# A change to a kernel

A Trainium2 kernel in raw Bass. Each change is traced through the code before it is run; then its result is given, and at the end why.

## The inputs

From the reference program:

~~~python
D_MODEL = 1024
BATCH = 1
SEQ = 512
DEPTH = 1
HEAD_DIM = 64
ATTN_HEADS = 8
ATTN_KV_HEADS = 2
ATTN_GROUP = ATTN_HEADS // ATTN_KV_HEADS
RET_HEADS = 8
ATTN_WIDTH = ATTN_HEADS * HEAD_DIM
KV_WIDTH = ATTN_KV_HEADS * HEAD_DIM
RET_WIDTH = RET_HEADS * HEAD_DIM
MIX_WIDTH = ATTN_WIDTH + RET_WIDTH
IN_PROJ = ATTN_WIDTH + 2 * KV_WIDTH + 4 * RET_WIDTH
WINDOW = 128
BLOCK = 128
RET_CHUNK = 128
ROPE_THETA = 10000.0
D_FF = -(-8 * D_MODEL // (3 * 256)) * 256
EPS = 1e-6
NEG_INF = -1e30
D_FF_2 = 2816
MLSTM_HEADS = 4
MLSTM_DQK = 128
MLSTM_DV = 256
MLSTM_CHUNK = 64
CONV_WIDTH = 4
FOX_HEADS = 16
FOX_DH = 64
FOX_BLOCK = 128
N_MOD = 9
MLSTM_QK = MLSTM_HEADS * MLSTM_DQK
MLSTM_V = MLSTM_HEADS * MLSTM_DV
FOX_W = FOX_HEADS * FOX_DH
MIX_SPLITS = (MLSTM_QK, MLSTM_QK, MLSTM_V, MLSTM_V, MLSTM_HEADS, MLSTM_HEADS, FOX_W, FOX_W, FOX_W, FOX_HEADS, D_MODEL, D_MODEL)
MIX_WIDTH_2 = 2 * MLSTM_QK + 2 * MLSTM_V + 2 * MLSTM_HEADS + 3 * FOX_W + FOX_HEADS + 2 * D_MODEL
def setup_inputs(seed=0):
    out = dict(first_inputs(seed))
    for name, value in second_inputs(seed + 1).items():
        if name != "x":
            out[name + "_2"] = value
    return out
def setup_inputs(seed=0):
    import zlib
    import numpy as np
    out = dict(_drawn_inputs(seed))
    spreads = {}
    factors = {'attn_norm_w': 2.814,
     'q_norm_w': 8.0,
     'k_norm_w': 8.0,
     'attn_sink': 8.0,
     'ret_norm_w': 6.735,
     'ffn_norm_w': 4.19,
     'b_ada_2': 4.579,
     'ffn1_norm_g_2': 8.0,
     'mix_norm_g_2': 8.0,
     'conv_b_2': 64.0,
     'mlstm_norm_g_2': 64.0,
     'fox_q_norm_g_2': 8.0,
     'fox_k_norm_g_2': 8.0,
     'ffn2_norm_g_2': 8.0,
     'conv_w_2': 8.0}
    for name, (base, spread) in spreads.items():
        noise = np.random.default_rng([zlib.crc32(name.encode()), seed]).standard_normal(out[name].shape)
        drawn = base * np.exp(spread * noise) if base else spread * noise
        out[name] = __import__('jax').numpy.asarray(drawn.astype(out[name].dtype))
    for name, factor in factors.items():
        out[name] = (out[name] * factor).astype(out[name].dtype)
    return out
~~~

## The kernel

This version passes the check below. Parts that the changes do not touch are left out, as marked.

~~~python
from contextlib import ExitStack
import numpy as np
import concourse.bass as bass
from concourse import mybir
F32 = mybir.dt.float32
F32R = mybir.dt.float32r
BF16 = mybir.dt.bfloat16
ALU = mybir.AluOpType
ACT = mybir.ActivationFunctionType
AX = mybir.AxisListType
P = 128
S = 512
D = 1024
KC = D // P
NB = S // P
DH = 64
# ... lines 17 to 23 left out
AH = 8
# ... lines 25 to 46 left out
for _name, _count in (("attn_norm", KC), ("ffn_norm", KC), ("ffn1_norm", KC), ("mix_norm", KC), ("ffn2_norm", KC),
                      ("q_norm", 1), ("k_norm", 1), ("ret_norm", RH // 2), ("sink", AH), ("decay_f", RH),
# ... lines 49 to 54 left out
PRIMED = ("act_lo", "ada_acc", "evac0", "evac1", "f_qk", "m_conv", "m_nMd", "m_out", "m_qk", "m_turned", "m_values",
          "m_weighted", "m_gated", "m_normed", "m_y", "mg", "mg_lo", "norm_sum", "probs_scaled", "rope_out", "row_split", "ssum",
          "w_lo", "x_lo", "y_lo", "yb_lo", "z_lo")
def build(nc, x_in, cols_in, const_in, rel_in, w_in, wd_in, ada_in, c_in, gates_in, out):
    ctx = ExitStack()
    with ctx:
# ... lines 61 to 63 left out
        def sem(name):
            if name not in sems:
                sems[name] = ctx.enter_context(nc.semaphore(name))
            return sems[name]
        def primed(count):
            return count + 1
# ... lines 70 to 79 left out
        ident = sb("ident", [P, P])
        ones = sb("ones", [P, P])
        blk = sb("blk", [P, P])
        identb = sb("identb", [P, P], BF16)
        ge = sb("ge", [P, P])
        geb = sb("geb", [P, P], BF16)
        leb = sb("leb", [P, P], BF16)
# ... lines 87 to 122 left out
        qall = sb("qall", [P, AH // 2, S], F32, abs_)
# ... lines 124 to 131 left out
        prob = sb("prob", [P, 2, S], F32, abs_)
# ... lines 133 to 135 left out
        kf = sb("kf", [P, S], F32, abs_)
# ... lines 137 to 194 left out
        mix.close()
        bank = [ctx.enter_context(nc.psum_tensor(f"bank{i}", [P, S], F32)) for i in range(8)]
        proj = bank[0:2]
        def c1(name, i=0, rows=slice(0, P)):
            if isinstance(i, int):
                return col[rows, COL[name] + i:COL[name] + i + 1]
            return col[rows, bass.ds(i + COL[name], 1)]
        def chunk(t, m):
            flat = t[:].rearrange("p c s -> p (c s)") if len(t.shape) == 3 else t
            return flat[:, m * S:m * S + S] if isinstance(m, int) else flat[:, bass.ds(m * S, S)]
        BESIDE = (((0, 0, 7),), ((0, 7, 8), (1, 0, 3), 0, (1, 3, 5)), ((1, 5, 8), (2, 0, 2), 1, (2, 2, 3)), ((2, 3, 6), 2, (2, 6, 8)))
        RET_BESIDE = (((0, 0, 8),), ((1, 0, 6),), ((1, 6, 8), (2, 0, 4)), ((2, 4, 8),))
        QT = 1 + AH // 2
        def keys(b):
            return max(0, b - 1), min(NB - 1, b + 1)
        def halves(e):
            return slice(e * DH, e * DH + DH), slice(DH - e * DH, P - e * DH)
# ... lines 212 to 217 stand in the diff
            if c < KC - 1:
                return "z_used", (r - 1) * (KC - 1) + c + 1
            return ("gates", 1) if r == 3 else ("mm_done", SLAB[FIRST[r]] + 2)
        block = ctx.enter_context(nc.Block())
        @block.sync
        def _(sp):
            for name in PRIMED:
                sp.sem_inc(sem(name), 1)
            def load(n, s, src, width):
                if not isinstance(n, int) or n >= 2:
                    sp.wait_ge(sem("w_lo"), primed(n - 1))
                sp.dma_start(raw[:, s, 0:width], src).then_inc(sem(f"raw_in{s}"), 16)
            def downs_before(n0):
                return sum(N_DOWN for d in ("down0", "down1", "down2") if SLAB[d] < n0)
            def load_wide(i, per, n0, k):
                n = n0 - downs_before(n0) + k
                src = w_in[n] if i is None else w_in[bass.ds(i * per + n, 1)].rearrange("a p n -> (a p) n")
# ... lines 235 to 255 left out
            for dst, at, n in ((blk, P, P), (rot, 2 * P, P), (sin, 5 * P + S, S), (cos, 5 * P, S), (ident, 0, P), (ge, 3 * P, P),
                               (leconst, 4 * P, P)):
                sp.dma_start(dst[:], const_in[:, at:at + n]).then_inc(sem("const_in"), 16)
# ... lines 259 to 297 left out
        def _(pool):
            def low_loop(n0, count, width):
                with pool.Fori(0, count // 2) as i:
                    for s in range(2):
                        pool.wait_ge(sem("w_hi"), i * 2 + (n0 + s + 1))
                        nc.gpsimd.tensor_tensor(wlo[:, s, 0:width], raw[:, s, 0:width], whi[:, s, 0:width].bitcast(F32),
# ... lines 304 to 328 left out
        def _(pe):
            def slab(n, s, b, uses, ih, il, chunks, first=True, last=True, ready=None, part=None):
# ... lines 331 to 335 left out
                for j in range(lo, hi):
# ... lines 337 to 339 left out
                    W = slice(j * P, j * P + P)
                    for a, (w, v) in enumerate(((whi, ih), (whi, il), (wlo, ih))):
                        mm = nc.tensor.matmul(proj[b][:], w[:, s, W], v[:, k, :], start=first and j == 0 and a == 0,
                                              stop=last and j == len(chunks) - 1 and a == 2, skip_group_check=True)
                if hi == len(chunks):
                    mm.then_inc(sem("mm_done"), 1)
# ... lines 346 to 348 left out
            def norm_sum(r):
                pe.wait_ge(sem("ssum"), primed((KC - 1) * (r + 1)))
                nc.tensor.matmul(bank[6][:], ones[:], ssum[:], start=True, stop=False, skip_group_check=True)
            def norm_sum_last(r):
                pe.wait_ge(sem("sq"), KC * (r + 1))
                nc.tensor.matmul(bank[6][:], ones[:], sqn[:, (KC - 1) % 2, :], start=False, stop=True,
                                 skip_group_check=True).then_inc(sem("norm_sum"), 1)
            def unscaled(r, hi, lo, dst, at, j, done, rows=P):
                for k in range(KC):
# ... lines 358 to 365 left out
                    if r > 1:
                        for a, w in enumerate((hi, lo)):
                            nc.tensor.matmul(bank[5][0:rows, at:at + 2], w(k), shs[:, r - 2, k, :], start=k == 0 and a == 0,
                                             stop=k == KC - 1 and a == 1, skip_group_check=True)
                    for a, (w, v) in enumerate(((hi, xh), (hi, xl), (lo, xh))):
                        mm = nc.tensor.matmul(dst, w(k), v[:, k, :], start=k == 0 and a == 0, stop=k == KC - 1 and a == 2,
                                              skip_group_check=True)
                    if k == KC - 1:
                        mm.then_inc(sem(done), 1)
                    elif j == 1:
                        mm.then_inc(sem("z_used"), 1)
            def unscaled_slab(r, s, dst, at, j):
                pe.wait_ge(sem("w_lo"), primed(SLAB[FIRST[r]] + s + 1))
                unscaled(r, lambda k: whi[:, s, k * P:(k + 1) * P], lambda k: wlo[:, s, k * P:(k + 1) * P], dst, at, j, "mm_done")
            def down(run):
                with pe.Fori(0, KC // 2) as i:
                    for s in range(2):
                        for f in range(2):
                            n = i * 4 + (SLAB[f"down{run}"] + 2 * s + f)
                            slab(n, f, s, i + (TILE[f"down{run}"] + s) // 2, acth, actl,
                                 range(f * HALF, f * HALF + HALF), first=f == 0, last=f == 1,
                                 ready=("act_lo", run * FC))
            def transpose_values(src, dst_bank, done):
                for b in range(NB):
                    tr = nc.tensor.transpose(dst_bank[:, b * P:(b + 1) * P], src[:, b * P:(b + 1) * P], ident[:])
                tr.then_inc(sem(done), 1)
            pe.wait_ge(sem("ones"), 1)
            def sums_and_turn(p):
                pe.wait_ge(sem("rope_raw"), p + 1)
# ... lines 395 to 421 stand in the diff
                    pe.wait_ge(sem("pT_copied"), t * 8 + (k - 1))
                else:
                    pe.wait_ge(sem("rope_out"), primed(t * 2 + QT))
                for j in range(window(k) // P):
                    tr = nc.tensor.transpose(bank[5 + k % 2][:, j * P:(j + 1) * P], prob[:, k % 2, j * P:(j + 1) * P], ident[:])
                tr.then_inc(sem("pT_ready"), 1)
            def win_values(t, b):
                lo, hi = keys(b)
                pe.wait_ge(sem("pT_copied"), t * 8 + (2 * b + 2))
                if b == 0:
                    if t > 0:
                        pe.wait_ge(sem("y_lo"), primed(t * 2 - 1))
                        pe.wait_ge(sem("ret_ln"), t)
                    pe.wait_ge(sem("vtok"), t + 1)
                for j in range(hi - lo + 1):
                    for e in range(2):
                        H = slice(e * DH, e * DH + DH)
                        mm = nc.tensor.matmul(bank[7][H, b * P:(b + 1) * P], vtok[:, lo + j, H], pT[:, e, j * P:(j + 1) * P],
                                              start=j == 0, stop=j == hi - lo, skip_group_check=True)
                mm.then_inc(sem("values"), 2)
            def ret_turn(t, j):
                pe.wait_ge(sem(f"evac{j}"), primed(t * 2 + (TILE["ret"] // 2 + 1)))
                if j == 0:
                    pe.wait_ge(sem("rope_out"), primed(t * 2 + QT))
# ... lines 446 to 448 left out
            def ret_keys_turn(t):
                pe.wait_ge(sem("rope_out"), primed(t * 2 + (QT + 2)))
                for b in range(NB):
                    tr = nc.tensor.transpose(bank[5][:, b * P:(b + 1) * P], rkf[:, b * P:(b + 1) * P], ident[:])
                tr.then_inc(sem("ret_kT"), 1)
            def ret_scores():
                for b in range(NB):
                    for e in range(2):
                        H, B = slice(e * DH, e * DH + DH), slice(b * P, (b + 1) * P)
                        mm = nc.tensor.matmul(bank[2 + e][:, B], rkf[H, B], rqf[H, B], start=True, stop=True, skip_group_check=True)
                        if b == NB - 1:
                            mm.then_inc(sem("ret_scores"), 1)
            def ret_states(t):
# ... lines 462 to 464 left out
                for e in range(2):
                    for b in range(NB):
                        mm = nc.tensor.matmul(kv[:, e, :, b], kz[:, b, e, :], rvtok[:, b, e * DH:e * DH + DH], start=True, stop=True,
                                              skip_group_check=True)
                mm.then_inc(sem("ret_kv"), 1)
            def ret_inner(t):
                pe.wait_ge(sem("ret_decayed"), t * 2 + 2)
                for b in range(NB):
                    for e in range(2):
                        H, B = slice(e * DH, e * DH + DH), slice(b * P, (b + 1) * P)
                        nc.tensor.matmul(bank[4][H, B], rvtok[:, b, H], prob[:, e, B], start=b == 0, stop=False, skip_group_check=True)
            def ret_cross(t):
                pe.wait_ge(sem("ret_pads"), 3)
                pe.wait_ge(sem("ret_qx"), t * 4 + 4)
                pe.wait_ge(sem("ret_state"), t * 2 + 2)
                for c in range(NB):
                    for e in range(2):
                        H, C = slice(e * DH, e * DH + DH), slice(c * P, (c + 1) * P)
                        at = 1 + e * NB * DH + c
                        mm = nc.tensor.matmul(bank[4][H, C], rst[:, at:at + NB * (DH - 1) + 1:NB], qx[:, e, C], start=False,
                                              stop=c == NB - 1, skip_group_check=True)
                mm.then_inc(sem("ret_values"), 1)
            def ret_sum(t):
                pe.wait_ge(sem("y_lo"), primed(t * 2 + 1))
                pe.wait_ge(sem("ret_sq"), t + 1)
                nc.tensor.matmul(bank[7][:], blk[:], rsq[:], start=True, stop=True).then_inc(sem("ret_ss"), 1)
            def mixing_step(t, more=True):
# ... lines 492 to 499 stand in the diff
                        wide("ret", t, 4, 1, part=(3, 6))
                    elif b == 0:
                        if t > 0:
                            wide("ret", t, 4, 0, part=(0, 4))
                            ret_sum(t - 1)
                        wide("ret", t, 4, 0, part=(4, KC))
                    else:
                        for j, lo, hi in RET_BESIDE[b]:
# ... lines 508 to 514 stand in the diff
                transpose_values(vraw, bank[4], "vT")
                wide("ret", t, 4, 3, part=(0, 5))
                ret_states(t)
                ret_inner(t)
                if more:
                    win_scores(t + 1, 0)
                wide("ret", t, 4, 3, part=(5, KC))
                ret_cross(t)
            for p in range(N_ATT):
                if p == 0:
                    wide("att", 0, 2, 0, ready=("z_lo", 0), part=(0, KC - 1))
                    norm_sum(0)
                    norm_sum_last(0)
                    wide("att", 0, 2, 0, ready=("z_lo", 0), part=(KC - 1, KC))
                    continue
                wide("att", 0, 2, p, part=(0, KC // 2))
                if p == 1:
                    pe.wait_ge(sem("const_ready"), 1)
                sums_and_turn(p - 1)
                if p == N_ATT - 1:
                    win_scores(0, 0)
# ... lines 536 to 539 left out
            for t in range(AH // 2 - 1):
                mixing_step(t)
            mixing_step(AH // 2 - 1, more=False)
            for s, lo, hi in ((0, 0, 2), (0, 2, KC - 1), (1, 0, KC // 2), (0, KC - 1, KC), (1, KC // 2, KC)):
                if (s, lo) == (0, 2):
                    ret_sum(AH // 2 - 1)
# ... lines 546 to 573 left out
            def mlstm_values(hd, b):
# ... lines 575 to 578 left out
                for j in range(3):
                    w = mv[:, b, j * P:(j + 1) * P] if j < 2 else ones[:]
                    mm = nc.tensor.matmul(bank[5 + j][:, b * P:S], w, sT[:, b % 2, 0:S - b * P], start=b == 0, stop=b == NB - 1,
                                          skip_group_check=True)
                mm.then_inc(sem("m_values"), 1)
            def mlstm_head(hd):
# ... lines 585 to 595 left out
                for b in range(NB):
                    tr = nc.tensor.transpose(bank[6][:, b * MH:(b + 1) * MH], arow[:, b * P:(b + 1) * P], ident[0:MH, 0:MH])
# ... lines 598 to 617 left out
            UA = AH * NB
            def fox_scores(t, tt, b):
                W = (b + 1) * P
# ... lines 621 to 624 left out
                for e in range(2):
                    H = slice(e * DH, e * DH + DH)
                    nc.tensor.matmul(bank[2 + e][:, 0:W], fq[H, tt, b * P:W], fk[H, tt, 0:W], start=True, stop=False,
                                     skip_group_check=True)
                for e in range(2):
                    H = slice(e * DH, e * DH + DH)
                    nc.tensor.matmul(bank[2 + e][:, 0:W], selp[H, tt, :], fsp[H, 0:W], start=False, stop=False,
                                     skip_group_check=True)
                for e in range(2):
                    nc.tensor.matmul(bank[2 + e][:, W - P:W], identb[:], leb[:], start=False, stop=True,
                                     skip_group_check=True).then_inc(sem("scores"), 1)
            def fox_turn(t, k):
# ... lines 637 to 639 left out
                for j in range(b + 1):
                    tr = nc.tensor.transpose(bank[5 + k % 2][:, j * P:(j + 1) * P], fprob[:, k % 2, j * P:(j + 1) * P], ident[:])
                tr.then_inc(sem("pT_ready"), 1)
            def fox_values(t, b):
# ... lines 644 to 647 left out
                for j in range(b + 1):
                    for e in range(2):
                        H = slice(e * DH, e * DH + DH)
                        mm = nc.tensor.matmul(bank[7][H, b * P:(b + 1) * P], fv[:, j, H], fpT[:, e, j * P:(j + 1) * P],
                                              start=j == 0, stop=j == b, skip_group_check=True)
                mm.then_inc(sem("values"), 2)
# ... lines 654 to 661 left out
            def fox_pair(i, tt, more=True):
                t = i * 2 + tt
                s = 3 * tt + 3
                for b in range(NB):
# ... lines 666 to 671 left out
                    for part in BESIDE[b]:
                        if isinstance(part, tuple):
                            j, lo, hi = part
                            if more:
# ... lines 676 to 679 left out
                        elif more and part < 2:
                            fox_sums(t + 1, i, s + part, part)
                        elif more:
# ... lines 683 to 696 left out
            fox_pair(FH // 4 - 1, 1, more=False)
# ... lines 698 to 709 left out
        def _(act):
            def split(i, per, n0, k, width):
# ... lines 712 to 715 left out
                nc.scalar.activation(whi[:, s, 0:width], raw[:, s, 0:width], ACT.Copy).then_inc(sem("w_hi"), 1)
            def width(name):
                return DC if name.startswith("down") else WC
            def steps(name, per, count, body, after=None, i0=0):
                def ahead_in(i, last):
                    def ahead(k):
                        if last and k >= per - 2:
                            if after:
                                split(0, 2, SLAB[after], k - (per - 2), width(after))
                        else:
                            split(i, per, SLAB[name] + i0 * per + 2, k, width(name))
# ... lines 727 to 736 left out
            def inverse_root(name, i, src, dst, width):
                nc.scalar.activation(dst, src, ACT.Ln, scale=1.0 / width, bias=epsc[:]).then_inc(sem(name + "_ln"), 1)
                act.wait_ge(sem(name + "_ln"), i + 1)
                nc.scalar.activation(dst, dst, ACT.Exp, scale=-0.5).then_inc(sem(name + "_rstd"), 1)
            def z_high(r, m, weight):
                nc.scalar.activation(chunk(xh, m), chunk(h, m), ACT.Identity, scale=weight(m)).then_inc(sem("z_hi"), 1)
            def norm(r, shift=None, splits={}):
                act.wait_ge(sem("norm_sum"), primed(r + 1))
                inverse_root("norm", r, bank[6][:], rstd[:], D)
                for c in range(KC):
# ... lines 747 to 755 left out
                    nc.scalar.activation(xh[:, c, :], tmp[c % 3], ACT.Identity, bias=sh).then_inc(sem("x_hi"), 1)
            act.preload_act_table_set("natural_log_exp_and_others")
            act.wait_ge(sem("ones"), 1)
            def attn_weight(m):
                return c1("attn_norm", m)
# ... lines 761 to 769 left out
            act.wait_ge(sem("norm_sum"), primed(1))
            inverse_root("norm", 0, bank[6][:], rstd[:], D)
            def rope_tile(p):
                act.wait_ge(sem(f"evac{p % 2}"), primed(p // 2 + 1))
                act.wait_ge(sem("rope_out"), primed(max(p - 1, 0)))
                nc.scalar.activation(rsq[:], pT[:, p % 2, :], ACT.Square)
                nc.scalar.activation(rraw[:, p % 2, :], pT[:, p % 2, :], ACT.Identity,
                                     scale=c1("q_norm" if p else "k_norm")).then_inc(sem("rope_raw"), 1)
                split(0, 2, 0, p + 2, WC)
            def rope_roots(p):
                act.wait_ge(sem("rope_ss"), p + 1)
                if p > 0:
                    act.wait_ge(sem("rope_out"), primed(p))
                inverse_root("rope", p, bank[5][:], rr[:], DH)
            def win_exps(t, k):
                e = k % 2
                act.wait_ge(sem("negmax"), t * 8 + (k + 1))
# ... lines 787 to 794 stand in the diff
                if k >= 2:
                    act.wait_ge(sem("values"), t * 8 + (k - 1))
                nc.scalar.activation(pT[:, k % 2, 0:window(k)], bank[5 + k % 2][:, 0:window(k)],
                                     ACT.Copy).then_inc(sem("pT_copied"), 1)
            def ret_bands(t):
                act.wait_ge(sem("decay_log"), t * 4 + 4)
                nc.scalar.activation(band[:], band[:], ACT.Exp).then_inc(sem("decay"), 1)
            def ret_query_decays(t):
                for d in range(2):
                    at = (t * 2 + d) * P
                    nc.scalar.activation(xi[:, at:at + P], rel[:, (2 + d) * P:(3 + d) * P], ACT.Exp,
                                         scale=lgp[:, d * 4 + t:d * 4 + t + 1]).then_inc(sem("ret_consts"), 1)
            def ret_key_decays():
                for d in range(2):
                    H = slice(d * DH, d * DH + DH)
                    nc.scalar.activation(zeta[:, d * RH:(d + 1) * RH], lg[:, d * RH:(d + 1) * RH], ACT.Exp,
                                         scale=rel[:, 4 * P + d:4 * P + d + 1]).then_inc(sem("ret_consts"), 1)
                    nc.scalar.activation(gam[H, :], lg[H, d * RH:(d + 1) * RH], ACT.Exp, scale=float(P)).then_inc(sem("ret_consts"), 1)
# ... lines 813 to 815 left out
            def mixing_step(t, more=True, tail=True):
# ... lines 817 to 835 left out
                if more:
# ... lines 837 to 862 left out
            with act.Fori(0, AH // 2 - 2) as i:
                mixing_step(i + 1)
            mixing_step(AH // 2 - 1, more=False)
            ret_roots(AH // 2 - 1)
# ... lines 867 to 895 left out
            def ff_first(run):
                n = SLAB[f"ff{run}"]
                act.wait_ge(sem("evac0"), primed(TILE[f"ff{run}"] // 2 + 1))
                if run > 0:
                    act.wait_ge(sem("z_bias"), (0, 1, 5)[run])
                    nc.scalar.activation(gsil[:, 0, :], aprod[:, 1, :], ACT.Silu, bias=fb[:, 0:1]).then_inc(sem("ff_sil"), 1)
# ... lines 902 to 920 left out
            def scale_of(r):
                if r == 1:
                    return lambda m: c1("ffn_norm", m)
# ... lines 924 to 935 left out
            nc.scalar.activation(zg[:], zt[:], ACT.Identity, bias=fb[0:96, 2:3]).then_inc(sem("gates_out"), 1)
            nc.scalar.activation(zi[:], zt[64:64 + MH, :], ACT.Identity, bias=fb[64:64 + MH, 2:3]).then_inc(sem("gates_out"), 1)
            act.wait_ge(sem("g_abs"), 1)
            nc.scalar.activation(zt[0:48, :], zt[0:48, :], ACT.Exp, scale=-1.0).then_inc(sem("g_exp"), 1)
            act.wait_ge(sem("g_exp"), 1)
            nc.scalar.activation(zt[0:48, :], zt[0:48, :], ACT.Ln, bias=ones[0:48, 0:1]).then_inc(sem("g_ln"), 1)
            def place_rows(dst, at):
                for j in range(3):
                    nc.scalar.activation(dst[32 * j:32 * j + MH, :], gsp[at:at + MH, j, :], ACT.Copy).then_inc(sem("m_rows"), 1)
            def conv_tile(hd, j, i, s):
                matmuls(i * 6 + (SLAB["mlstm"] + s + 1))
                act.wait_ge(sem("m_conv"), primed(hd * 2))
                nc.scalar.activation(qz[:, j, CONV - 1:], proj[j][:], ACT.Identity,
                                     bias=c1("b_mlstm", i * 6 + s)).then_inc(sem(f"evac{j}"), 1)
                split(i, 6, SLAB["mlstm"], s + 2, WC)
            def mlstm_weight(hd, b):
                act.wait_ge(sem("m_weighted"), primed(hd * NB + max(b - 1, 0)))
                a = acol[:, bass.ds(hd + b * MH, 1)]
                if b < NB - 1:
                    nc.scalar.activation(Dm[:, b % 2, P:S - b * P], nM[:, (b + 1) * P:S], ACT.Exp, bias=a)
                nc.scalar.activation(Dm[:, b % 2, 0:P], nMd[:, b * P:(b + 1) * P], ACT.Exp, bias=a).then_inc(sem("m_D"), 1)
            def mlstm_head(hd, more=True, first=False):
                n = SLAB["mlstm"]
                for j in range(2):
                    matmuls(hd * 6 + (n + j + 3))
                    act.wait_ge(sem("m_turned"), primed(hd * 2))
                    nc.scalar.activation(mvT[:, j, :], proj[j][:], ACT.Identity,
                                         bias=c1("b_mlstm", hd * 6 + (j + 2))).then_inc(sem(f"evac{j}"), 1)
# ... lines 964 to 977 left out
                nc.scalar.activation(so[:, 0, :], proj[0][:], ACT.Identity,
                                     bias=c1("b_mlstm", hd * 6 + 4)).then_inc(sem("evac0"), 1)
# ... lines 980 to 991 left out
                nc.scalar.activation(emm[:], bank[5][:], ACT.Exp).then_inc(sem("m_emm"), 1)
# ... lines 993 to 997 left out
                nc.scalar.activation(so[:, 1, :], proj[1][:], ACT.Identity,
                                     bias=c1("b_mlstm", hd * 6 + 5)).then_inc(sem("evac1"), 1)
# ... lines 1000 to 1007 left out
                if more:
# ... lines 1009 to 1016 left out
                if more:
# ... lines 1018 to 1023 left out
            def fox_tile(p, i, s, j, later=False):
                matmuls(i * 6 + (SLAB["fox"] + s + 1))
                act.wait_ge(sem("f_qk"), primed(p * 2))
                bias = c1("b_fox", i * 6 + s)
                nc.scalar.activation(fsq[:, j, :], proj[s % 2][:], ACT.Square, bias=bias)
                nc.scalar.activation(fraw[:, j, :], proj[s % 2][:], ACT.Identity, bias=bias).then_inc(sem(f"evac{s % 2}"), 1)
# ... lines 1030 to 1036 left out
            mlstm_head(MH - 1, more=False)
            UA = AH * NB
            def fox_exps(t, k):
                W = (k // 2 + 1) * P
                act.wait_ge(sem("negmax"), t * 8 + (UA + k + 1))
                act.wait_ge(sem("pT_ready"), t * 8 + (UA + k - 1))
                st = stat[:, k % 2, :]
                nc.scalar.activation(fprob[:, k % 2, 0:W], bank[2 + k % 2][:, 0:W], ACT.Exp, bias=st[:, 1:2],
                                     accum_out=st[:, 2:3]).then_inc(sem("probs"), 1)
            def fox_copy(t, k):
                W = (k // 2 + 1) * P
                act.wait_ge(sem("pT_ready"), t * 8 + (UA + k + 1))
                act.wait_ge(sem("values"), t * 8 + (UA + k - 1))
                nc.scalar.activation(fpT[:, k % 2, 0:W], bank[5 + k % 2][:, 0:W], ACT.Copy).then_inc(sem("pT_copied"), 1)
            def fox_values(i, s):
                matmuls(i * 6 + (SLAB["fox"] + s + 1))
                nc.scalar.activation(fvraw[:], proj[s % 2][:], ACT.Identity,
                                     bias=c1("b_fox", i * 6 + s)).then_inc(sem(f"evac{s % 2}"), 1)
            def fox_roots(p, j):
                act.wait_ge(sem("f_ss"), p * 2 + (j + 1))
                nc.scalar.activation(frs[:, j, :], bank[4][:], ACT.Ln, scale=1.0 / DH, bias=epsc[:]).then_inc(sem("f_ln"), 1)
                act.wait_ge(sem("f_ln"), p * 2 + (j + 1))
                nc.scalar.activation(frs[:, j, :], frs[:, j, :], ACT.Exp, scale=-0.5).then_inc(sem("f_rstd"), 1)
            def merge_tile(j):
# ... lines 1061 to 1063 left out
                else:
                    nc.scalar.activation(sg[:, j // 2, :], proj[0][:], ACT.Identity,
                                         bias=c1("b_merge", j // 2)).then_inc(sem("evac0"), 1)
                split(0, 4, SLAB["merge"], j + 2, WC)
            def fox_pair(i, tt, more=True):
                t = i * 2 + tt
                s = 3 * tt + 3
                for b in range(NB):
# ... lines 1072 to 1076 left out
                    if b == 1 and more:
# ... lines 1078 to 1081 left out
                    if not more and b > 0:
                        merge_tile(b - 1)
                    if more and b == 1:
                        split(i, 6, SLAB["fox"], s + 2, WC)
                        fox_roots(t + 1, 0)
                    if more and b == 2:
                        fox_tile(t + 1, i, s + 1, 1)
                        fox_roots(t + 1, 1)
                if more:
# ... lines 1091 to 1095 left out
                if more:
# ... lines 1097 to 1107 left out
            fox_pair(FH // 4 - 1, 1, more=False)
# ... lines 1109 to 1111 left out
            def merge_step(i, ahead):
                n = SLAB["merge"] + 4
                for j in range(2):
                    matmuls(i * 4 + (n + 2 * j + 1))
                    act.wait_ge(sem("evac1"), primed(i * 2 + (TILE["merge"] // 2 + j + 1)))
                    nc.scalar.activation(sg[:, j, :], proj[0][:], ACT.Sigmoid,
                                         bias=c1("b_merge", i * 2 + (j + 2))).then_inc(sem("evac0"), 1)
# ... lines 1119 to 1135 left out
        def _(dve):
# ... lines 1137 to 1151 left out
            def norm(r, weight, shift=None, beside=None):
# ... lines 1153 to 1171 left out
                for c in range(KC):
# ... lines 1173 to 1175 left out
                    if c == 3 and r == 3:
                        beside()
# ... lines 1178 to 1187 left out
            for c in range(KC):
                z_low(0, c, lambda m: c1("attn_norm", m))
# ... lines 1190 to 1194 left out
            V.tensor_scalar(c1("q_norm"), c1("q_norm"), DH ** -0.5, None, ALU.mult).then_inc(sem("q_scale"), 1)
# ... lines 1196 to 1206 left out
            V.tensor_copy(identb[:], ident[:])
            V.tensor_copy(geb[:], ge[:])
            V.tensor_copy(leb[:], leconst[:]).then_inc(sem("const_ready"), 1)
            def rope_part(p, slot, turned, part):
                if part == 0:
                    dve.wait_ge(sem("rope_rot"), p + 1)
                    dve.wait_ge(sem("rope_out"), primed(p))
# ... lines 1214 to 1216 left out
            def normed_rope(p, dst):
# ... lines 1218 to 1223 left out
                V.tensor_tensor(dst, rt[:, 0, :], rr[:], ALU.mult).then_inc(sem("rope_out"), 1)
            def ret_rope(t, j, part):
# ... lines 1226 to 1228 left out
                else:
                    dve.wait_ge(sem("rope_part"), p * 2 + 2)
                    V.tensor_tensor((rqf, rkf)[j][:], rt[:, 0, :], rt[:, 1, :], ALU.add).then_inc(sem("rope_out"), 1)
# ... lines 1232 to 1238 left out
            def ret_queries(t):
                dve.wait_ge(sem("rope_out"), primed(t * 2 + (QT + 1)))
                for e in range(2):
                    H = slice(e * DH, e * DH + DH)
                    for d in range(2):
                        at = xi[:, bass.ds(t * (2 * P) + d * P, P)][H].unsqueeze(1).to_broadcast([DH, NB - 1, P])
                        C = slice((1 - d) * P, (NB - d) * P)
                        V.tensor_tensor(qx[d * DH:d * DH + DH, e, C].rearrange("p (b n) -> p b n", b=NB - 1),
                                        rqf[H, C].rearrange("p (b n) -> p b n", b=NB - 1), at, ALU.mult).then_inc(sem("ret_qx"), 1)
            def ret_keys(t):
                dve.wait_ge(sem("ret_kT"), t + 1)
                for d in range(2):
                    z = zeta[:, bass.ds(t * 2 + d * RH, 2)].unsqueeze(1).unsqueeze(3).to_broadcast([P, NB, 2, DH])
                    V.tensor_tensor(kz[:, :, :, d * DH:d * DH + DH], bank[5][:].rearrange("p (b e n) -> p b e n", b=NB, e=2), z,
                                    ALU.mult).then_inc(sem("ret_kz"), 1)
            def ret_decayed(t, e):
                dve.wait_ge(sem("ret_scores"), t * 2 + (e + 1))
                D = band[:, e * P:(e + 1) * P].unsqueeze(1).to_broadcast([P, NB, P])
                V.tensor_tensor(prob[:, e, :].rearrange("p (b n) -> p b n", b=NB), bank[2 + e][:].rearrange("p (b n) -> p b n", b=NB),
                                D, ALU.mult).then_inc(sem("ret_decayed"), 1)
            def ret_scans(t):
                dve.wait_ge(sem("ret_pads"), 3)
                dve.wait_ge(sem("ret_g"), t * 2 + 2)
                dve.wait_ge(sem("ret_kv"), t + 1)
                F, B = slice(0, DH), slice(DH, P)
# ... lines 1264 to 1279 stand in the diff
                dve.wait_ge(sem("probs"), t * 8 + (k + 1))
                V.reciprocal(st[:, 5:6], st[:, 2:3]).then_inc(sem("rden"), 1)
                dve.wait_ge(sem("rden"), t * 8 + (k + 1))
                V.tensor_scalar(prob[:, k % 2, 0:W], prob[:, k % 2, 0:W], st[:, 5:6], None,
                                ALU.mult).then_inc(sem("probs_scaled"), 1)
            def ret_decay_logs(t):
                bands = [band[:, e * P:(e + 1) * P] for e in range(2)]
                for e in range(2):
                    V.tensor_scalar(bands[e], rel[:, 0:P], lg[:, bass.ds(t * 2 + e, 1)], None,
                                    ALU.mult).then_inc(sem("decay_log"), 1)
                for e in range(2):
                    at = slice(e * NB * DH, (e + 1) * NB * DH)
                    V.tensor_scalar(gpat[:, at], rel[:, 4 * P + 2 + at.start:4 * P + 2 + at.stop], gam[:, bass.ds(t * 2 + e, 1)], None,
                                    ALU.mult).then_inc(sem("ret_g"), 1)
                for e in range(2):
                    dve.wait_ge(sem("decay_log"), t * 4 + 2)
                    V.scalar_tensor_tensor(bands[e], rel[:, P:2 * P], lg[:, bass.ds(t * 2 + (RH + e), 1)], bands[e], ALU.mult,
                                           ALU.add).then_inc(sem("decay_log"), 1)
            def ret_gated(t):
# ... lines 1299 to 1301 left out
                V.scalar_tensor_tensor(ry[:], ry[:], c1("ret_norm", t), rsil[:], ALU.mult, ALU.mult).then_inc(sem("ret_y"), 1)
# ... lines 1303 to 1308 left out
            def mixing_step(t, more=True, tail=True):
# ... lines 1310 to 1316 left out
                        ret_tile(t, 0)
                    if b + 1 < NB:
                        win_maxima(t, 2 * b + 2)
                        win_maxima(t, 2 * b + 3)
                    if b == 0:
                        ret_decay_logs(t)
                    if b == 1 and tail:
                        ret_out(t - 1)
                    if b == 2:
                        for part in range(3):
                            ret_rope(t, 0, part)
                        ret_tile(t, 1)
                ret_queries(t)
                for part in range(3):
                    ret_rope(t, 1, part)
                ret_tile(t, 2)
                ret_keys(t)
# ... lines 1334 to 1339 stand in the diff
                if more:
                    win_maxima(t + 1, 0)
                    win_maxima(t + 1, 1)
                    win_scale(t + 1, 0)
                    win_scale(t + 1, 1)
                ret_tile(t, 3)
            dve.wait_ge(sem("lg"), 2)
            for e in range(2):
# ... lines 1348 to 1353 stand in the diff
                    win_maxima(0, 1)
                    win_scale(0, 0)
                normed_rope(p, qall[:, p - 1, :] if p else kf[:])
                att_scaled(p + 1)
                if p == QT - 1:
                    win_scale(0, 1)
            V.memset(rst[:], 0.0).then_inc(sem("ret_pads"), 1)
            V.memset(qx[0:DH, :, 0:P], 0.0).then_inc(sem("ret_pads"), 1)
            V.memset(qx[DH:P, :, S - P:S], 0.0).then_inc(sem("ret_pads"), 1)
            dve.wait_ge(sem("rel_in"), 16)
            dve.wait_ge(sem("ret_consts"), 12)
            mixing_step(0, tail=False)
            with dve.Fori(0, AH // 2 - 2) as i:
                mixing_step(i + 1)
            mixing_step(AH // 2 - 1, more=False)
            ret_gated(AH // 2 - 1)
            ret_out(AH // 2 - 1)
            def scale_of(r):
                if r == 1:
                    return lambda m: c1("ffn_norm", m)
# ... lines 1374 to 1399 left out
            def shift_column(at, dst, rows=slice(0, P)):
                V.tensor_reduce(fb[rows, dst:dst + 1], bank[5][rows, at:at + 2], AX.X, ALU.add).then_inc(sem("z_bias"), 1)
# ... lines 1402 to 1421 left out
            def ada_part(i, r0, s):
                dve.wait_ge(sem(f"ada_in{s % 2}"), i * 32 + ((r0 + s) // 2 * 16 + 16))
                W = adaw[:, s % 2, :]
                V.scalar_tensor_tensor(W, W, 1.0, crow[:], ALU.mult, ALU.mult,
# ... lines 1426 to 1437 left out
            def modulations(r0, r1, v0, v1):
                at = slice(3 * r0 * KC, 3 * r1 * KC)
                V.tensor_tensor(modc[:, at], modc[:, at], col[:, COL["b_ada"] + at.start:COL["b_ada"] + at.stop],
# ... lines 1441 to 1456 left out
            norm(1, lambda c: c1("ffn_norm", c))
# ... lines 1458 to 1490 left out
            def gates_scaled():
# ... lines 1492 to 1496 left out
                V.tensor_tensor(fb[R, 2:3], fb[R, 2:3], c1("b_gates", rows=R), ALU.add).then_inc(sem("g_bias"), 1)
            norm(3, lambda c: scl[:, KC + c:KC + c + 1], shift=3, beside=gates_scaled)
# ... lines 1499 to 1502 left out
            V.tensor_scalar(qz[:, 0, CONV - 1:], qz[:, 0, CONV - 1:], fb[:, 3:4], c1("b_mlstm"), ALU.add,
# ... lines 1504 to 1531 left out
            for g in range(MH):
                V.tensor_scalar(sel[:, g, :], ones[0:96, :], c1("sel", g, rows=slice(0, 96)), None,
                                ALU.mult).then_inc(sem("sel_ready"), 1)
            def convolve(hd):
                for j in range(2):
                    dve.wait_ge(sem(f"evac{j}"), primed(hd * 3 + (TILE["mlstm"] // 2 + 1)))
                    dve.wait_ge(sem("m_qk"), primed(hd * 2))
                    cw = lambda tap: c1("conv_w", hd * (2 * CONV) + (j * CONV + tap))
                    V.tensor_scalar(cv[:, j, :], qz[:, j, 0:S], cw(0), c1("conv_b", hd * 2 + j), ALU.mult,
# ... lines 1541 to 1545 left out
            def mlstm_head(hd, more=True):
# ... lines 1547 to 1550 left out
                for b in range(NB):
                    W = S - b * P
# ... lines 1553 to 1555 left out
                    V.scalar_tensor_tensor(sT[:, b % 2, 0:W], bank[2 + b % 2][:, 0:W], DQK ** -0.5, Dm[:, b % 2, 0:W], ALU.mult,
# ... lines 1557 to 1571 left out
                for j in range(2):
                    V.scalar_tensor_tensor(hn[:, j, :], hm[:, j, :], c1("mlstm_norm", hd * 2 + j), hrs[:], ALU.mult,
# ... lines 1574 to 1578 left out
                if more:
# ... lines 1580 to 1590 left out
            for at in (0, 64):
                V.tensor_tensor(fsp[at:at + 16, :], fg, fsp[32:48, :].bitcast(F32), ALU.subtract).then_inc(sem("f_rows"), 1)
            with dve.Fori(0, MH - 1) as hd:
                mlstm_head(hd)
            mlstm_head(MH - 1, more=False)
            UA = AH * NB
            def fox_maxima(t, k):
                maxima(t * 8 + UA, k, (k // 2 + 1) * P)
            def fox_scale(t, k):
                st = stat[:, k % 2, :]
                W = (k // 2 + 1) * P
                dve.wait_ge(sem("probs"), t * 8 + (UA + k + 1))
                V.reciprocal(st[:, 5:6], st[:, 2:3]).then_inc(sem("rden"), 1)
                dve.wait_ge(sem("rden"), t * 8 + (UA + k + 1))
                V.tensor_scalar(fprob[:, k % 2, 0:W], fprob[:, k % 2, 0:W], st[:, 5:6], None,
                                ALU.mult).then_inc(sem("probs_scaled"), 1)
            def fox_normed(p, par, j):
                dve.wait_ge(sem("f_rstd"), p * 2 + (j + 1))
                V.scalar_tensor_tensor((fq, fk)[j][:, par, :], fraw[:, j, :], c1(("fox_q", "fox_k")[j], p), frs[:, j, :], ALU.mult,
                                       ALU.mult).then_inc(sem("f_qk"), 1)
            def fox_selector(p, par):
                V.tensor_scalar(selp[:, par, :], ones[:], c1("selp", p), None, ALU.mult).then_inc(sem("f_sel"), 1)
            def fox_pair(i, tt, more=True):
                t = i * 2 + tt
                for b in range(NB):
# ... lines 1616 to 1618 left out
                    if more and b > 1:
# ... lines 1620 to 1623 left out
                if more:
# ... lines 1625 to 1643 left out
            fox_pair(FH // 4 - 1, 1, more=False)
# ... lines 1645 to 1669 left out
def constants():
    p = np.arange(P)
    ident = np.eye(P, dtype=np.float32)
# ... lines 1673 to 1683 left out
    const = np.concatenate([ident, blk, rot, ge, le, np.cos(ang), np.sin(ang)], 1).astype(np.float32)
# ... lines 1685 to 1698 left out
def kernel(**inputs):
# ... lines 1700 to 1710 left out
    pair = [np.r_[t * DH:(t + 1) * DH, (t + 4) * DH:(t + 5) * DH] for t in range(AH // 2)]
    kv0 = AH * DH
# ... lines 1713 to 1716 left out
    order = np.concatenate([c for t in range(AH // 2) for c in (pair[t], np.arange(AH * DH + t * P, AH * DH + (t + 1) * P))])
# ... lines 1718 to 1736 left out
    for at, c in gate_rows:
        gw[:, at:at + c.stop - c.start] = w_mix[:, c]
        gb[at:at + c.stop - c.start, 0] = b_mix[c]
# ... lines 1740 to 1767 left out
~~~

## The check

Each version is built for the chip and then run in the instruction-level simulator with its race detector on. The run must end, and the outputs must be finite and agree with the reference within bounds. A version can fail by a data race, a semaphore race, a deadlock, NaN or inf, wrong values, a read of memory that it has not written, or a refusal by the build. The simulator fills memory that was never written with NaN and refuses most reads of bytes that still belong to an earlier tile. The race detector takes semaphore waits and drains, with what follows from them, as order. Queue order serves between TensorE's matmuls and transposes, except in the row-tile case below; on another engine it does not order a compute instruction's write after an earlier compute instruction's read, whatever the distance. It also counts as data races, when nothing orders them, two engines on one PSUM bank and 32-partition quadrant, reads included; two matmuls from different row tiles of one tiling mode into one bank and quadrant; and two Pool instructions in which different Q7 cores both read or both write the same 16 partitions, the cores being counted from each operand's start partition. A wait on an engine's compute instruction covers its earlier compute instructions. Most reads of SBUF or PSUM bytes last written under another tensor's name are refused, padding included.

## Change 1, to the kernel above

~~~diff
--- before.py
+++ after.py
@@ -212,6 +212,7 @@
         def window(k):
             lo, hi = keys(k // 2)
             return (hi - lo + 1) * P
+        SINK = 3 * P
         FIRST = {1: "ff0", 2: "ff1", 3: "mlstm", 4: "ff2"}
         NORM = (1, 2, 4)
         def chunk_free(r, c):
@@ -395,27 +396,29 @@
                 pe.wait_ge(sem("rope_out"), primed(p))
                 nc.tensor.matmul(bank[5][:], blk[:], rsq[:], start=True, stop=True).then_inc(sem("rope_ss"), 1)
                 nc.tensor.matmul(bank[6][:], rot[:], rraw[:, p % 2, :], start=True, stop=True).then_inc(sem("rope_rot"), 1)
-            def win_scores(t, b):
+            def win_scores(t, b, beside=lambda: None):
                 lo, hi = keys(b)
                 W = window(2 * b)
                 if b > 0:
                     pe.wait_ge(sem("probs"), t * 8 + 2 * b)
-                elif t == 0:
-                    pe.wait_ge(sem("rope_out"), primed(2))
                 else:
-                    pe.wait_ge(sem("ret_decayed"), t * 2)
+                    pe.wait_ge(sem("sink"), t * 2 + 2)
+                    if t == 0:
+                        pe.wait_ge(sem("rope_out"), primed(2))
                 C = slice(lo * P, (hi + 1) * P)
                 for e in range(2):
                     H = slice(e * DH, e * DH + DH)
-                    nc.tensor.matmul(bank[2 + e][:, 0:W], qall[H, t, b * P:(b + 1) * P], kf[H, C], start=True, stop=False, skip_group_check=True)
+                    nc.tensor.matmul(bank[2 + e][:, SINK - W:SINK], qall[H, t, b * P:(b + 1) * P], kf[H, C], start=True, stop=False,
+                                     skip_group_check=True)
+                beside()
                 for e in range(2):
                     dst = bank[2 + e]
                     if b > 0:
-                        nc.tensor.matmul(dst[:, 0:P], identb[:], geb[:], start=False, stop=b == NB - 1, skip_group_check=True)
+                        mm = nc.tensor.matmul(dst[:, SINK - W:SINK - W + P], identb[:], geb[:], start=False, stop=b == NB - 1,
+                                              skip_group_check=True)
                     if b < NB - 1:
-                        nc.tensor.matmul(dst[:, W - P:W], identb[:], leb[:], start=False, stop=True, skip_group_check=True)
-                    nc.tensor.matmul(dst[:, W:W + 1], ident[:], c1("sink", t + e * (AH // 2)), start=True, stop=True,
-                                     skip_group_check=True).then_inc(sem("scores"), 1)
+                        mm = nc.tensor.matmul(dst[:, SINK - P:SINK], identb[:], leb[:], start=False, stop=True, skip_group_check=True)
+                    mm.then_inc(sem("scores"), 1)
             def win_turn(t, k):
                 pe.wait_ge(sem("probs_scaled"), primed(t * 8 + (k + 1)))
                 if k >= 2:
@@ -492,8 +495,12 @@
                 for b in range(NB):
                     win_turn(t, 2 * b)
                     win_turn(t, 2 * b + 1)
-                    if b + 1 < NB:
-                        win_scores(t, b + 1)
+                    if b == 0:
+                        win_scores(t, 1)
+                    elif b + 1 < NB:
+                        win_scores(t, b + 1, beside=lambda: win_values(t, b - 1))
+                    else:
+                        win_values(t, NB - 2)
                     if b == 1:
                         wide("ret", t, 4, 1, part=(0, 3))
                         ret_turn(t, 0)
@@ -508,7 +515,7 @@
                             wide("ret", t, 4, j, part=(lo, hi))
                     if b == 2:
                         ret_turn(t, 1)
-                    win_values(t, b)
+                win_values(t, NB - 1)
                 ret_keys_turn(t)
                 ret_scores()
                 pe.wait_ge(sem("evac0"), primed(t * 2 + (TILE["ret"] // 2 + 2)))
@@ -787,8 +794,8 @@
                 if k >= 2:
                     act.wait_ge(sem("pT_ready"), t * 8 + (k - 1))
                 st = stat[:, e, :]
-                W = window(k) + 1
-                nc.scalar.activation(prob[:, e, 0:W], bank[2 + e][:, 0:W], ACT.Exp, bias=st[:, 1:2],
+                W = window(k)
+                nc.scalar.activation(prob[:, e, 0:W + 1], bank[2 + e][:, SINK - W:SINK + 1], ACT.Exp, bias=st[:, 1:2],
                                      accum_out=st[:, 2:3]).then_inc(sem("probs"), 1)
             def win_copy(t, k):
                 act.wait_ge(sem("pT_ready"), t * 8 + (k + 1))
@@ -1264,16 +1271,20 @@
                 V.tensor_tensor_scan(rst[F, 2:S + 2], gpat[F, :], bank[6][F, :], 0.0, ALU.mult, ALU.add).then_inc(sem("ret_state"), 1)
                 V.tensor_tensor_scan(rst[B, S - 1::-1], gpat[B, ::-1], bank[6][B, ::-1], 0.0, ALU.mult,
                                      ALU.add).then_inc(sem("ret_state"), 1)
-            def maxima(u, k, width):
+            def sinks(t):
+                for e in range(2):
+                    V.tensor_copy(bank[2 + e][:, SINK:SINK + 1], c1("sink", t + e * (AH // 2))).then_inc(sem("sink"), 1)
+            def maxima(u, k, width, at=0):
                 st = stat[:, k % 2, :]
                 dve.wait_ge(sem("scores"), u + (k + 1))
                 if not isinstance(u, int) or u + k > 0:
                     dve.wait_ge(sem("probs_scaled"), primed(u + (k - 1)))
-                V.tensor_reduce(st[:, 0:1], bank[2 + k % 2][:, 0:width], AX.X, ALU.max).then_inc(sem("rowmax"), 1)
+                V.tensor_reduce(st[:, 0:1], bank[2 + k % 2][:, at:at + width], AX.X, ALU.max).then_inc(sem("rowmax"), 1)
                 dve.wait_ge(sem("rowmax"), u + (k + 1))
                 V.tensor_scalar(st[:, 1:2], st[:, 0:1], -1.0, None, ALU.mult).then_inc(sem("negmax"), 1)
             def win_maxima(t, k):
-                maxima(t * 8, k, window(k) + 1)
+                dve.wait_ge(sem("sink"), t * 2 + 2)
+                maxima(t * 8, k, window(k) + 1, at=SINK - window(k))
             def win_scale(t, k):
                 st = stat[:, k % 2, :]
                 W = window(k)
@@ -1334,6 +1345,9 @@
                 dve.wait_ge(sem("decay"), t + 1)
                 for e in range(2):
                     ret_decayed(t, e)
+                if more:
+                    dve.wait_ge(sem("ret_decayed"), t * 2 + 2)
+                    sinks(t + 1)
                 dve.wait_ge(sem("y_hi"), t + 1)
                 V.tensor_tensor(chunk(yl, t * 2), bank[7][:], chunk(yh, t * 2).bitcast(F32), ALU.subtract).then_inc(sem("y_lo"), 1)
                 ret_scans(t)
@@ -1348,6 +1362,7 @@
                 H = slice(e * DH, e * DH + DH)
                 V.tensor_copy(lgp[H, :].rearrange("p (d t) -> p d t", d=2), lg[H, :].rearrange("p (d t e) -> p d t e", d=2, e=2)[:, :, :, e]
                               ).then_inc(sem("lgp"), 1)
+            sinks(0)
             for p in range(QT):
                 if p == QT - 1:
                     win_maxima(0, 0)
~~~

### Trace

**1. The hunks in order.**
- `SINK = 3 * P` = 384 is a fixed column.
- `win_scores` right-aligns scores at `SINK - W:SINK` in banks 2 and 3. It drops the identity matmul of the sink, calls `beside()` between the products and the masks, and takes `sink` in place of `ret_decayed`.
- PE `mixing_step` delays `win_values(t, b)` into `win_scores(t, b + 2)` or the last trip. `win_values(t, 3)` follows the loop.
- `win_exps` reads `SINK - W:SINK + 1` and still writes `prob[:, e, 0:W + 1]`.
- DVE gains `sinks(t)`, which writes column 384 of banks 2 and 3. `maxima` gains `at`, and `win_maxima` waits on `sink`.
- DVE `mixing_step` calls `sinks(t + 1)` after `ret_decayed`. `sinks(0)` stands before the rope loop.

**2. Columns and masks.** `keys` gives b=0: (0,1), W=256; b=1: (0,2), W=384; b=2: (1,3), W=384; b=3: (2,3), W=256.
- b=0 writes 128:384, with `leb` on 256:384, the last key block.
- b=1 and b=2 write 0:384, with `geb` on 0:128 and `leb` on 256:384.
- b=3 writes 128:384, with `geb` on 128:256, its first block.

Each mask meets the same key block as before. The exp reads W+1 columns, the last being 384, and puts the sink at `prob[W]`. `win_scale` and `win_turn` use only W columns, and `accum_out` still includes the sink. Every column that is read has a writer.

**3. Does a later `start=True` destroy the sink?** At b=1 to 3 the first product clears written-bits over the whole 2 KiB bank. The Trainium skill's PSUM page says that only bits are cleared, and bytes outside the output keep their data. No matmul from `win_scores` names column 384, so nothing accumulates onto or overwrites it. The masks land on columns whose bits the product has just set, so they add. The VectorE write does not depend on the bits. The value survives four score groups.

**4. Who overwrites column 384?** `ret_scores` writes all 512 columns of banks 2 and 3 with `start=True`. DVE `ret_decayed(t, e)` then waits `ret_scores` ≥ 2t+1 and 2t+2 and reads the banks. The new code waits `ret_decayed` ≥ 2t+2 and then runs `sinks(t + 1)`. Thus the copy comes after both the PE write and the DVE read. For t=0 the counts are `ret_decayed` 2 and `sink` going from 2 to 4. For t=2 they are 6, and 6 to 8. At t=3 `more=False` and no copy is owed.

**5. PE against the sink write.** `win_scores(t + 1, 0)` waits `sink` ≥ 2(t+1)+2: 4, 6 and 8 for the next steps, each being the full count. The removed wait `ret_decayed` ≥ 2(t+1) protected the DVE read. DVE now waits for that same value before the `sink` increment, so it is inherited. For t=0, `sink` ≥ 2 joins the retained `rope_out` wait. PE and DVE therefore do not overlap on the banks. ACT reads after `negmax`, which follows `scores` and the `sink` wait. ACT's last exp is ahead of `win_turn(t, 7)`, hence ahead of `ret_scores`.

**6. Operands of `sinks`.** The output is fp32 [128,1] in PSUM, a legal 4-byte write. The input is one SBUF column. `c1("sink", t + 4e)` with a loop expression takes the `bass.ds` branch, as other columns do. DVE has already consumed `c1("attn_norm", …)` and `c1("q_norm")` from the same tensor. `sinks(0)` precedes every printed use of banks 2 and 3. The earlier printed PE work uses proj and banks 5 and 6. The left-out part of that stretch is not judged.

**7. Are score increments complete?** `mm` is `leb` for b=0, 1 and 2 and `geb` for b=3, one increment per e. `scores` still rises by two per b. `maxima` waits k+1, so even k needs only bank 2's group and odd k bank 3's. While DVE reads bank 2, PE writes bank 3. The stop flags end each group once.

**8. Can the moved values deadlock?** PE order for one t is now: turns 0 and 1, scores 1; turns 2 and 3, score products 2, values 0, masks 2; turns 4 and 5, products 3, values 1, masks 3; turns 6 and 7, values 2, values 3.
- `win_turn(2)` and `win_turn(3)` need `pT_copied` 1 and 2. Copies 0 and 1 need no `values` wait.
- `win_copy(2)` needs `values` ≥ 8t+1, supplied by values 0, which waits only for `pT_copied` 8t+2.
- Turns 4 and 5 need `pT_copied` 3 and 4. Those copies need values 0, already queued.
- Values 1 needs `pT_copied` 4. Copies 4 and 5 need values 1, queued before turns 6 and 7 ask for copies 5 and 6.
- Values 2 needs copy 6. Copies 6 and 7 need `values` 5 and 6, which values 2 supplies. Values 3 needs 8.

The chain closes provided ACT runs exp 3 before copy 2, and likewise later. ACT's `mixing_step` is left out. Copy 2 depends on turn 2, and an ACT order putting it ahead of exp 3 would now lock. No printed line shows such an order.

**9. Other waits inside values 0.** It waits `y_lo` primed(2t-1), `ret_ln` ≥ t and `vtok` ≥ t+1, and now holds back masks 2. `y_lo` number 2t-1 is the attention chunk of step t-1, before DVE enters step t. It is not `ret_out(t - 1)`, which stands after `win_maxima(t, 4)` and would have formed a cycle. `ret_ln` t follows `ret_sum(t - 1)`, issued in trip b=0. ACT already had to supply it before copy 2. The producer of `vtok` is not printed.

**10. Bank 7, pT and neighbours.** `ret_sum(t - 1)` writes bank 7 in trip 0, and values 0 starts later after `ret_ln`. Each pT slot is rewritten only after its values group: copies 2 and 3 wait 8t+1 and 8t+2, and values 0 adds 2. Turns 2 and 3 running ahead write banks 5 and 6, guarded by `pT_copied`. `ret_turn(t, 0)` and `ret_turn(t, 1)` remain after values 0 and values 1. `ret_keys_turn` writes bank 5 after values 3, whose wait covers copy 6. The products of e=0 and e=1 go to separate banks. The interposed values write bank 7 with K=128, so no new pair of row tiles shares a bank.

**11. Python details.** The lambda uses b when it is called, inside the same trip. `fox_maxima` keeps `at=0`. `sink` has DVE as its only printed producer, rises monotonically to 8, and each printed wait asks for a completed pair.

**12. Forecast.** The riskiest new access is the VectorE write of column 384 in a bank shared with score and retention matmuls. It is closed by `dve.wait_ge(sem("ret_decayed"), t * 2 + 2)` on one side and `pe.wait_ge(sem("sink"), t * 2 + 2)` on the other. The residual risk is ACT's unseen interleaving of exps and copies. The printed lines point to a pass.

Verdict before the run: it passes the check (chance of passing: 83 in 100).

### Result

The version passed the check. It also gave the right result on a Trainium2 chip.

## Why change 1 passed

A near version failed with a data race:

~~~text
PsumBankConflict: PSUM bank conflict (core 0): PE WRITE(bank2) and the earlier DVE WRITE(bank2) both use PSUM bank 2, partitions 0-31, and nothing orders them: the earlier instruction is DVE instruction #114 and engine PE is only synchronized with DVE instructions through #113.
Prior Instruction I-7341 : DVE TensorCopy wait:S[ret_decayed]>=2 out=[dt.float32@bank2_set+384:[[512, 128], [1, 1]]] in=[dt.float32@col_set+47:[[283, 128], [1, 1]]]  update:S[sink]++1
[cut]
~~~

From that version to this one:

~~~diff
--- before.py
+++ after.py
@@ -402,8 +402,8 @@
                 if b > 0:
                     pe.wait_ge(sem("probs"), t * 8 + 2 * b)
-                elif t == 0:
-                    pe.wait_ge(sem("rope_out"), primed(2))
                 else:
-                    pe.wait_ge(sem("ret_decayed"), t * 2)
+                    pe.wait_ge(sem("sink"), t * 2 + 2)
+                    if t == 0:
+                        pe.wait_ge(sem("rope_out"), primed(2))
                 C = slice(lo * P, (hi + 1) * P)
                 for e in range(2):
~~~

The most exposed access is `sinks(t + 1)`, a VectorE write into banks 2 and 3 just before TensorE starts the next step's scores there. `pe.wait_ge(sem("sink"), t * 2 + 2)` in `win_scores` makes PE wait for both copies: 2 at t=0, then 4, 6 and 8.

The near version lacks that wait and keeps `ret_decayed` ≥ `t * 2`. Its message names DVE #114, a `TensorCopy` to `bank2_set+384` that itself waits `ret_decayed>=2`. PE is synchronized only through #113, likely the second `ret_decayed` multiply. The same value releases both the copy and PE, so nothing orders their two writes. They touch different columns, but the stated check and the Trainium skill's PSUM page both count a conflict by bank and 32-partition quadrant.

On the other side, `dve.wait_ge(sem("ret_decayed"), t * 2 + 2)` puts the copy after the retention reads, and through `ret_scores` after PE's writes. Waiting for `sink` therefore also covers what the removed wait covered.

The sink value then stays. Later `start=True` products clear written-bits, not data, by the skill page, and no score matmul names column 384.

The trace in hindsight. The forecast was right. Steps 4 and 5 decided it: they close the pair that the near version's message names, with the right counts.

Step 8 is false where it says values 0 "waits only for `pT_copied` 8t+2". For t>0 it also waits `y_lo` ≥ primed(2t-1) and `ret_ln` ≥ t, and at every t `vtok` ≥ t+1. Step 9 brings these in and rightly finds that `y_lo` does not need `ret_out(t - 1)`. Step 8 also mixes counts with copy indices: "Values 2 needs copy 6" is false by the numbering of its next sentence, where copy 6 waits on values 2. Values 2 waits `pT_copied` ≥ 8t+6, which copies 4 and 5 complete, and turns 6 and 7 wait on copies 4 and 5 likewise, so the chain still closes.

Step 8 left open ACT's unprinted order of exps and copies, step 9 the producer of `vtok`, and step 6 the left-out stretch. The passing run settles them for the simulator; the chip run gave the right result too.

To carry over. When another engine begins to write part of a PSUM bank just before matmuls reuse that bank, check that the matmuls are ordered after the new write, for example by a wait on its own semaphore at its full count or on a later compute instruction of that engine. A wait on the event that releases the new write does not order it, even when the columns are disjoint.
